# A change to a kernel

A Trainium2 kernel in raw Bass. Each change is traced through the code before it is run; then its result is given, and at the end why.

## The inputs

From the reference program:

~~~python
D_MODEL = 1024
BATCH = 1
SEQ = 256
DEPTH = 1
DEC_BATCH = 8
DEC_SEQ = 1
PAST_LEN = 1024
PAGE_SIZE = 128
ATT_HEADS = 8
ATT_HD = D_MODEL // ATT_HEADS
ATT_W = ATT_HEADS * ATT_HD
ROT_DIM = ATT_HD // 4
ROPE_THETA = 500000.0
MOBA_BLOCK = 256
MOBA_TOPK = 3
Q_BLOCK = 64
ML_HEADS = 4
ML_HD = D_MODEL // ML_HEADS
ML_W = ML_HEADS * ML_HD
ML_CHUNK = 64
EPS = 1e-6
SPLIT_SIZES = (ATT_W, ATT_W, ATT_W, ATT_W, ML_W, ML_W, ML_W, ML_W, ML_W, D_MODEL, D_MODEL, ML_HEADS, ML_HEADS)
PROJ_W = 4 * ATT_W + 5 * ML_W + 2 * D_MODEL + 2 * ML_HEADS
kernel_name = 'moba_mlstm_parallel_hybrid_step'
_drawn_inputs = setup_inputs
def setup_inputs(seed: int = 0) -> dict:
    key = jax.random.key(seed)
    ks = jax.random.split(key, 20)
    n_pages = PAST_LEN // PAGE_SIZE
    n_used = DEC_BATCH * n_pages
    n_pool = (n_used * 5) // 4
    nrm = jax.random.normal
    page_table = jax.random.permutation(ks[0], n_pool)[:n_used].reshape(DEC_BATCH, n_pages).astype(jnp.int32)
    b_gates = jnp.concatenate([0.1 * nrm(ks[1], (DEPTH, ML_HEADS)), 3.0 + 0.5 * nrm(ks[2], (DEPTH, ML_HEADS))], axis=-1)
    return {
        'x_prompt': nrm(ks[3], (BATCH, SEQ, D_MODEL), jnp.float32),
        'x_sample': nrm(ks[4], (DEC_BATCH, DEC_SEQ, D_MODEL), jnp.float32),
        'cache_k': nrm(ks[5], (DEPTH, n_pool, PAGE_SIZE, ATT_HEADS, ATT_HD), jnp.float32),
        'cache_v': nrm(ks[6], (DEPTH, n_pool, PAGE_SIZE, ATT_HEADS, ATT_HD), jnp.float32),
        'page_table': page_table,
        'state_mlstm_C': 0.05 * nrm(ks[7], (DEPTH, DEC_BATCH, ML_HEADS, ML_HD, ML_HD), jnp.float32),
        'state_mlstm_n': 0.1 * nrm(ks[8], (DEPTH, DEC_BATCH, ML_HEADS, ML_HD), jnp.float32),
        'state_mlstm_m': 0.5 * nrm(ks[9], (DEPTH, DEC_BATCH, ML_HEADS), jnp.float32),
        'norm_w': 1.0 + 0.02 * nrm(ks[10], (DEPTH, D_MODEL), jnp.float32),
        'w_in': nrm(ks[11], (DEPTH, D_MODEL, PROJ_W), jnp.float32) * D_MODEL ** -0.5,
        'b_gates': b_gates,
        'q_norm_w': 1.0 + 0.02 * nrm(ks[12], (DEPTH, ATT_HD), jnp.float32),
        'k_norm_w': 1.0 + 0.02 * nrm(ks[13], (DEPTH, ATT_HD), jnp.float32),
        'mh_norm_w': 1.0 + 0.02 * nrm(ks[14], (DEPTH, ML_HD), jnp.float32),
        'w_proj_attn': nrm(ks[15], (DEPTH, ATT_W, D_MODEL), jnp.float32) * ATT_W ** -0.5,
        'w_proj_mlstm': nrm(ks[16], (DEPTH, ML_W, D_MODEL), jnp.float32) * ML_W ** -0.5,
        'w_out': nrm(ks[17], (DEPTH, D_MODEL, D_MODEL), jnp.float32) * D_MODEL ** -0.5,
    }
def setup_inputs(seed=0):
    import zlib
    import numpy as np
    out = dict(_drawn_inputs(seed))
    spreads = {}
    factors = {'cache_k': 3.907,
     'cache_v': 3.163,
     'q_norm_w': 8.0,
     'k_norm_w': 7.568,
     'mh_norm_w': 23.896}
    for name, (base, spread) in spreads.items():
        noise = np.random.default_rng([zlib.crc32(name.encode()), seed]).standard_normal(out[name].shape)
        drawn = base * np.exp(spread * noise) if base else spread * noise
        out[name] = __import__('jax').numpy.asarray(drawn.astype(out[name].dtype))
    for name, factor in factors.items():
        out[name] = (out[name] * factor).astype(out[name].dtype)
    return out
~~~

## The kernel

This version passes the check below. Parts that the changes do not touch are left out, as marked.

~~~python
from contextlib import ExitStack
import numpy as np
import concourse.bass as bass
from concourse import mybir
F32 = mybir.dt.float32
F32R = mybir.dt.float32r
I32 = mybir.dt.int32
ALU = mybir.AluOpType
ACT = mybir.ActivationFunctionType
AX = mybir.AxisListType
ds = bass.ds
P = 128
LO = 32
D = 1024
SEQ = 256
NB = 8
T = SEQ + NB
KC = D // P
HEADS = 8
HD = 128
MH = 4
MHD = 256
EC = MHD // P
PAST = 1024
PAGE = 128
PAGES = PAST // PAGE
BLOCK = 256
PPB = BLOCK // PAGE
NBLK = PAST // BLOCK
TOPK = 3
ROT = HD // 4
THETA = 500000.0
EPS = 1e-6
SCALE = HD ** -0.5
BIG = 1e30
AQ, AK, AV, AZ, MQ, MK, MV, MO, MZ, GA, GM, GATES = (D * i for i in range(12))
GROUPS = [AK, MQ, MK, MV, AV, MO, AZ, MZ]
CHUNKS = 2 * len(GROUPS)
WRAW = 8
WSPLIT = 4
AHEAD = 3
LOW = AHEAD - 1
KSLOTS = 4
VSLOTS = 8
CSLOTS = NB
JOBS = 4
BLANKS = 6
C_ID, C_ONE, C_EPS, C_PICKB, C_FIRST = 0, 128, 256, 257, 288
C_ROT, C_MASK, C_TRIT, C_COS, C_SIN, C_RANK, C_END = (
    288, 416, 800, 928, 928 + T, 928 + 2 * T, 928 + 2 * T + 32)
GW = LO + MH
VG = 4
VW = D // VG
VC = 32
NNEW = MHD + VC
BODY = JOBS * CHUNKS
LAST = BODY + 5 * KC
START, PERIOD = 2, 9
SUMS, SELECT, SHIFT, EXP, VALUES, TOTAL, GATHER = 9, 10, 11, 12, 13, 14, 20
def due(g, lag):
    b, left = divmod(g - START - lag, PERIOD)
    return b if left == 0 and 0 <= b < NB else None
def key_page(g):
    b, pg = divmod(g - START, PERIOD)
    return b * PAGES + pg if 0 <= b < NB and pg < PAGES else None
def value_pair(g):
    for p in range(PAGES // 2):
        b = due(g, VALUES + 2 * p)
        if b is not None:
            return b, p
    return None
class Chain:
    def __init__(self, eng, sem):
        self.eng, self.sem, self.n = eng, sem, 0
    def link(self, ins):
        self.n += 1
        ins.then_inc(self.sem, 1)
        self.eng.wait_ge(self.sem, self.n)
    def step(self, ins):
        self.n += 1
        ins.then_inc(self.sem, 1)
    def join(self):
        self.eng.wait_ge(self.sem, self.n)
def build(nc, a, o):
    ctx = ExitStack()
    with ctx:
        def sb(name, shape, dt=F32):
            return ctx.enter_context(nc.sbuf_tensor(name, shape, dt))
        def sem(name):
            return ctx.enter_context(nc.semaphore(name))
        cst = sb("cst", [P, C_END])
        cols = sb("cols", [P, KC + 2 + EC])
        bg = sb("bg", [GW, 1])
        whi = sb("whi", [P, WSPLIT, KC, P], F32R)
        xn2 = sb("xn2", [P, 2, KC, T], F32R)
        wraw_at = nc.sbuf_base
        wraw = sb("wraw", [P, WRAW, KC, P])
        wlo = nc.alloc_sbuf_tensor_at("wlo", [P, WRAW, KC, P], F32R, offset=wraw_at)
        kpages = sb("kpages", [P, KSLOTS, D])
        vlast_at = nc.sbuf_base + 4 * (VSLOTS - 1) * D
        vpages = sb("vpages", [P, VSLOTS, D])
        qT = sb("qT", [P, HEADS, T])
        mlg = sb("mlg", [P, KC, T])
        mvq = sb("mvq", [P, 2 * MHD])
        vpad = sb("vpad", [P, EC, P + VC // 2])
        ptab = sb("ptab", [1, NB * PAGES], I32)
        qbc_at = nc.sbuf_base
        qbc = sb("qbc", [P, 2, D])
# ... lines 109 to 134 left out
        nnew = sb("nnew", [P, MH, MHD // VG])
        sco = sb("sco", [P, 2, PAGES, HEADS])
        prob = sb("prob", [P, 2, PAGES * HEADS + VC])
        mlg2_at = nc.sbuf_base
        mlg2 = sb("mlg2", [P, 2, KC, T], F32R)
# ... lines 140 to 145 left out
        gmax = sb("gmax", [P, NB, HEADS])
# ... lines 147 to 171 left out
        pj = [ctx.enter_context(nc.psum_tensor(f"pj{i}", [P, 512], F32)) for i in range(2)]
        wk = [ctx.enter_context(nc.psum_tensor(f"wk{i}", [P, 512], F32)) for i in range(4)]
        pa = [ctx.enter_context(nc.psum_tensor(f"pa{i}", [P, 512], F32)) for i in range(2)]
# ... lines 175 to 242 left out
        q_dram = nc.dram_tensor("q_dram", (NB, D), F32, kind="Internal").ap()
        rows_dram = nc.dram_tensor("rows_dram", (MH, 2 * SEQ), F32, kind="Internal").ap()
        block = ctx.enter_context(nc.Block())
        @block.sync
        def _(sp):
            def load_w(n):
                if n >= WRAW:
                    sp.wait_ge(proj, n - WRAW + 1)
                sp.dma_start(wraw[:, n % WRAW].rearrange("p k c -> p (k c)"), a["weights"][n]).then_inc(wload[n % WRAW], 16)
            def load_states(j, h):
                if j:
                    sp.wait_ge(cstore[h], 16 * j)
                sp.dma_start(cslot[:, 2 * h:2 * h + 2].rearrange("p b c e -> p (b c e)"),
                             a["states"][j, :, 2 * h * EC * MHD:2 * (h + 1) * EC * MHD]).then_inc(cload[h], 16)
# ... lines 257 to 272 left out
            for j in range(JOBS):
                for k in range(len(GROUPS)):
                    for half in range(2):
                        load_w(HEADS + CHUNKS * j + 2 * k + half)
                    if k >= 3 and k - 3 < NB // 2:
                        load_states(j, k - 3)
            for m in range(5):
                for c in range(KC):
                    load_w(HEADS + BODY + KC * m + c)
                if m == 3:
                    sp.wait_ge(k_used, KSLOTS + NB * PAGES)
                    sp.dma_start(xres[:, :, :].rearrange("p k t -> p (k t)"), a["tokens"]).then_inc(xres_load, 16)
            for first, last in ((0, 2), (2, 4), (4, 6), (6, 7), (7, 8)):
# ... lines 286 to 297 left out
        def _(pool):
            for odd in range(2):
                pool.memset(prob[:, odd, PAGES * HEADS:], 0.0).then_inc(blank, 1)
            pool.memset(qmask[:, :, :], 0.0).then_inc(blank, 1)
            pool.memset(vpad[:, :, :], 0.0).then_inc(blank, 1)
            pool.dma_start(ptab[:, :], a["page_table"].rearrange("(o b) n -> o (b n)", o=1)).then_inc(table_load, 16)
            pool.wait_ge(table_load, 16)
            def page(cache, tile, s, used):
                phys = pool.value_load(ptab[0:1, ds(s, 1)], min_val=0, max_val=cache.shape[1] - 1)
                pool.wait_ge(used, s + 1)
                src = cache[0, ds(phys, 1)].rearrange("o t h d -> t (o h d)")
                return pool.dma_start(tile, src)
            def keys(s):
                page(a["cache_k"], kpages[:, s % KSLOTS, :], s, k_used).then_inc(kload[s % KSLOTS], 16)
            def values(s):
                page(a["cache_v"], vpages[:, s % VSLOTS, :], s, v_used).then_inc(vload[s % VSLOTS], 16)
            def queries(b):
                if b >= 2:
                    pool.wait_ge(k_used, KSLOTS + PAGES * (b - 1))
                pool.dma_start(qbc[0:1, b % 2, :], q_dram[b:b + 1, :]).then_inc(q_row[b % 2], 16)
            def spread_queries(b):
                pool.wait_ge(q_row[b % 2], 16 * ((b + 1) // 2))
                nc.gpsimd.partition_broadcast(qbc[:, b % 2, :], qbc[0:1, b % 2, :]).then_inc(q_spread, 1)
                pool.wait_ge(q_spread, b + 1)
            def decay_rows(j):
                if j:
                    pool.wait_ge(n_ps, j)
                    pool.wait_ge(va_ready, j)
                    pool.wait_ge(h_ready, j)
                pool.dma_start(wt[0:1, 0:SEQ], rows_dram[j:j + 1, 0:SEQ]).then_inc(row_load, 16)
                pool.dma_start(emt[0:1, :], rows_dram[j:j + 1, SEQ:2 * SEQ]).then_inc(row_load, 16)
            def spread_rows(j):
                pool.wait_ge(row_load, 32 * (j + 1))
                nc.gpsimd.partition_broadcast(wt[:, 0:SEQ], wt[0:1, 0:SEQ]).then_inc(row_spread, 1)
                nc.gpsimd.partition_broadcast(emt, emt[0:1, :]).then_inc(row_spread, 1)
                pool.wait_ge(row_spread, 2 * (j + 1))
            def spread_values(j, c):
                pool.wait_ge(mv_ready, 2 * j + 2)
                if c >= 2:
                    pool.wait_ge(c_ready, NB * j + 2 * (c - 1))
                elif j:
                    pool.wait_ge(c_ready, NB * (j - 1) + 2 * (c + 3))
                nc.gpsimd.partition_broadcast(mvb[:, c % 2, 0:2 * MHD], mvq[c * VC:c * VC + 1, :]).then_inc(v_spread, 1)
                pool.wait_ge(v_spread, VG * j + c + 1)
            pool.wait_ge(proj, 2)
            for s in range(KSLOTS):
                keys(s)
            for s in range(VSLOTS - 1):
                values(s)
            pool.wait_ge(rows_ready, 1)
            pool.dma_start(rows_dram, rows[:, :, :].rearrange("p a t -> p (a t)")).then_inc(row_put, 16)
            pool.wait_ge(row_put, 16)
            decay_rows(0)
            spread_rows(0)
            pool.wait_ge(qs_ready, 2)
            pool.dma_start(q_dram, qs[:, :]).then_inc(q_put, 16)
            nc.gpsimd.partition_broadcast(qbc[:, 0, :], qs[0:1, :]).then_inc(q_spread, 1)
            pool.wait_ge(q_put, 16)
            queries(1)
            pool.wait_ge(q_spread, 1)
            values(VSLOTS - 1)
            for g in range(LAST):
                b = due(g, SELECT)
                if b is not None:
                    pool.wait_ge(mx_ready, b + 1)
                    nc.gpsimd.partition_all_reduce(gmax[:, b, :], mx[:, b % 2, :], P, bass.bass_isa.ReduceOp.max).then_inc(gmax_ready, 1)
                    pool.wait_ge(gmax_ready, b + 1)
                s = key_page(g)
                if s is not None:
                    if s + KSLOTS < NB * PAGES:
                        keys(s + KSLOTS)
                    if s % PAGES == 0 and 2 <= s // PAGES + 1 < NB:
                        queries(s // PAGES + 1)
                    if s % PAGES == 2 and s // PAGES + 1 < NB:
                        spread_queries(s // PAGES + 1)
                pair = value_pair(g)
                if pair is not None:
                    for s in range(pair[0] * PAGES + 2 * pair[1] + VSLOTS, pair[0] * PAGES + 2 * pair[1] + VSLOTS + 2):
                        if s < NB * PAGES:
                            values(s)
                if g < BODY and g % CHUNKS == 10:
                    spread_values(g // CHUNKS, 0)
                    spread_values(g // CHUNKS, 1)
                if g < BODY and g % CHUNKS in (12, 13):
                    spread_values(g // CHUNKS, g % CHUNKS - 10)
                if g % CHUNKS == 13 and g // CHUNKS + 1 < JOBS:
                    decay_rows(g // CHUNKS + 1)
                if g % CHUNKS == 14 and g // CHUNKS + 1 < JOBS:
                    spread_rows(g // CHUNKS + 1)
        @block.tensor
        def _(pe):
            mm = nc.tensor.matmul
            def tr(out, in_, rows_):
                return nc.tensor.transpose(out, in_, ident[0:rows_, 0:rows_])
            pe.wait_ge(blank, 3)
            for _ in range(BLANKS):
                mm(wk[3][:, 0:NB * VC], qmask[:, 0, 0:P], qmask[:, 0, :], start=True, stop=True)
            pe.wait_ge(boot_c, 16)
            for k in (2, 3, 6, 7):
                pe.wait_ge(xsq_dve, k // 4 + 1)
                last = mm(wk[0][:, 0:T], ones, xsq[:, k, :], start=(k == 2), stop=(k == KC - 1))
            last.then_inc(xss_ps, 1)
            pe.wait_ge(boot_g, 32)
            for k in range(KC):
                pe.wait_ge(xn_ready, k + 1)
                last = mm(pa[0][0:GW, 0:T], wg[:, k, :], xT[:, k, :], start=(k == 0), stop=(k == KC - 1))
            last.then_inc(gate_ps, 1)
            def project(bank, n, src, parts=None):
                pe.wait_ge(whi_ready, n + 1)
                q = n % WSPLIT
                if src is mrg2 and parts:
                    pe.wait_ge(wlo_ready, n + 1)
                    for k in range(KC):
                        pe.wait_ge(parts, k + 1)
                        mm(bank[:, 0:T], whi[:, q, k, :], src[:, 0, k, :], start=(k == 0), stop=False)
                        mm(bank[:, 0:T], wlo[:, n % WRAW, k, :], src[:, 0, k, :], start=False, stop=False)
                        last = mm(bank[:, 0:T], whi[:, q, k, :], src[:, 1, k, :], start=False, stop=(k == KC - 1))
                    last.then_inc(proj, 1)
                    return
                if parts:
                    for k in range(KC):
                        pe.wait_ge(xhi_ready, k // 2 + 1)
                        mm(bank[:, 0:T], whi[:, q, k, :], src[:, 0, k, :], start=(k == 0), stop=False)
                    pe.wait_ge(wlo_ready, n + 1)
                    for k in range(KC):
                        mm(bank[:, 0:T], wlo[:, n % WRAW, k, :], src[:, 0, k, :], start=False, stop=False)
                    for k in range(KC):
                        pe.wait_ge(parts, k + 1)
                        last = mm(bank[:, 0:T], whi[:, q, k, :], src[:, 1, k, :], start=False, stop=(k == KC - 1))
                    last.then_inc(proj, 1)
                    return
                for k in range(KC):
                    for g in range(2):
                        mm(bank[:, 0:T], whi[:, q, k, :], src[:, g, k, :], start=(k == 0 and g == 0), stop=False)
                pe.wait_ge(wlo_ready, n + 1)
                for k in range(KC):
                    last = mm(bank[:, 0:T], wlo[:, n % WRAW, k, :], src[:, 0, k, :], start=False, stop=(k == KC - 1))
                last.then_inc(proj, 1)
            def norm_sums(ss, ro, i, src):
                mm(ss[:, 0:T], ones, sq[:, i, :], start=True, stop=True)
                mm(ro[:, 0:T], rot, src, start=True, stop=True).then_inc(norm_ps, 1)
            for h in range(HEADS + 1):
                if h < HEADS:
                    if h >= 2:
                        pe.wait_ge(evac, h - 1)
                    project(pj[h % 2], h, xn2, parts=xlo_ready if h == 0 else None)
                if h >= 1:
                    g = h - 1
# ... lines 446 to 451 left out
            def query_rows(bank, first):
                for h in range(first, first + 4):
                    last = tr(bank[0:NB, (h - first) * P:(h - first + 1) * P], qT[:, h, SEQ:T], P)
                last.then_inc(qs_ps, 1)
            def keys_side(j, i):
                if i in (1, 3):
                    n = i // 2
                    pe.wait_ge(evac, HEADS + j * CHUNKS + n + 1)
                    if n == 0:
                        pe.wait_ge(pT_ready, 2 * j) if j else pe.wait_ge(q_ready, HEADS)
                        pe.wait_ge(attg_ready, 2 * j)
                    else:
                        pe.wait_ge(cn_ready, j) if j else pe.wait_ge(qs_ready, 2)
                        pe.wait_ge(mrs_ready, j + 1)
                    norm_sums(wk[2 * n], wk[2 * n + 1], n, kT[:, n, :])
# ... lines 467 to 495 left out
            def states_side(j, i):
# ... lines 497 to 509 left out
                if i == 8:
# ... lines 511 to 518 left out
                    for half in range(NB // VG):
                        for d in range(EC):
                            for g in range(VG):
# ... lines 522 to 524 left out
                                mm(wk[1][g * VC:(g + 1) * VC, 0:MHD], qmask[:, d, b * VC:(b + 1) * VC], cslot[:, b, d, :],
                                   start=(half == 0 and d == 0), stop=(half == 1 and d == EC - 1))
                    pe.wait_ge(w_ready, j + 1)
                    part = MHD // VG
                    for t in range(2):
                        col = SEQ - 1 if t == 0 else 383
                        for q in range(VG):
                            last = mm(wk[1][q * VC:(q + 1) * VC, NNEW:NNEW + part], wt[:, col:col + 1].broadcast_to([P, VC]),
# ... lines 533 to 549 left out
                    mm(wk[3][:, 0:SEQ], ones, sw[:, 0:SEQ], start=True, stop=False)
                    mm(wk[3][:, P:SEQ], ones, sw[:, SEQ:384], start=False, stop=True).then_inc(den_ps, 1)
                    for e in range(EC):
                        mm(wk[1][:, e * SEQ:(e + 1) * SEQ], mv_nat[:, 0, e * P:(e + 1) * P], sw[:, 0:SEQ], start=True, stop=False)
                        last = mm(wk[1][:, e * SEQ + P:(e + 1) * SEQ], mv_nat[:, 1, e * P:(e + 1) * P], sw[:, SEQ:384],
                                  start=False, stop=True)
                    last.then_inc(num_ps, 1)
                if i == 11:
                    pe.wait_ge(va_ready, j + 1)
                    pe.wait_ge(vnat_ready, j + 1)
                    for d in range(EC):
                        for t in range(2):
                            last = mm(wk[2][:, d * MHD:(d + 1) * MHD], mk_nat[:, t, d * P:(d + 1) * P], va[:, t, :],
                                      start=(t == 0), stop=(t == 1))
                    last.then_inc(cn_ps, 1)
                if i == 14:
                    pe.wait_ge(hst_read, j + 1)
                    pe.wait_ge(sqh_ready, j + 1)
                    for e in range(EC):
                        last = mm(wk[3][:, 0:T], ones, sq[:, e, :], start=(e == 0), stop=(e == 1))
                    last.then_inc(mln_ps, 1)
            def cache_side(g):
                b = due(g, SUMS)
                if b is not None:
                    pe.wait_ge(k_used, KSLOTS + PAGES * (b + 1))
                    pe.wait_ge(g_read, b)
                    mm(page_sums[b % 2], ones, sco[:, b % 2].rearrange("p a h -> p (a h)"), start=True, stop=True).then_inc(g_ps, 1)
                pair = value_pair(g)
                if pair is not None:
                    b = pair[0]
                    if pair[1] == 0:
                        pe.wait_ge(prob_ready, b + 1)
                        pe.wait_ge(accr_ready, b)
                    for pg in (2 * pair[1], 2 * pair[1] + 1):
                        s = b * PAGES + pg
                        pe.wait_ge(vload[s % VSLOTS], 16 * (s // VSLOTS + 1))
                        for q in range(VG):
                            first = pg * HEADS + q * (HEADS // VG)
                            last = mm(pv[q * VC:(q + 1) * VC, 0:VW], prob[:, b % 2, first:first + VC],
                                      vpages[:, s % VSLOTS, q * VW:(q + 1) * VW], start=(pg == 0), stop=(pg == PAGES - 1))
                        last.then_inc(v_used, 1)
            def beside(g):
                if g == 0:
                    pe.wait_ge(q_ready, HEADS)
                    query_rows(pa[1], 0)
                    query_rows(wk[2], 4)
                    pe.wait_ge(rows_ready, 1)
                    for t in range(2):
                        tr(pa[0][:, t * MH:(t + 1) * MH], gr[:, 2, t * P:(t + 1) * P], MH)
                    tr(pa[0][0:NB, 2 * MH:3 * MH], gr[:, 0, SEQ:T], MH)
                    tr(pa[0][0:NB, 3 * MH:4 * MH], gr[:, 1, SEQ:T], MH).then_inc(gtr_ps, 1)
                if g == 5:
                    pe.wait_ge(gexp_ready, 1)
                    mm(pa[0][:, 64:64 + 96], ones[0:NB, 0:P], gexp[:, :, :].rearrange("p a b -> p (a b)"), start=True, stop=True)\
                        .then_inc(bcg_ps, 1)
                keys_side(g // CHUNKS, g % CHUNKS)
                states_side(g // CHUNKS, g % CHUNKS)
                cache_side(g)
            for g in range(BODY):
                pe.wait_ge(evac, HEADS + g - 1)
                project(pj[g % 2], HEADS + g, xn2)
# ... lines 611 to 616 left out
            def sample_tokens():
                pe.wait_ge(ep_dve, 1)
                mm(wk[0][:, 0:64], ones, epi[:, 0, :], start=True, stop=True).then_inc(ep_ps, 1)
            def sample_totals():
                pe.wait_ge(l_read, NB)
                pe.wait_ge(ep_dve, 3)
                mm(wk[0][:, 0:64], ones, lsum[:, :, :].rearrange("p b h -> p (b h)"), start=True, stop=True).then_inc(l_ps, 1)
            def sample_values():
                pe.wait_ge(acc_put, 32 * NB)
                pe.wait_ge(mrs_ready, JOBS + 1)
                tr(wk[3][:, 0:64], arow[:, :], HEADS * NB).then_inc(acc_ps, 1)
            for i in range(5 * KC):
                m, c = i // KC, i % KC
                if i < 2:
                    pe.wait_ge(evac, HEADS + BODY - 1 + i)
                elif i == 2:
                    pe.wait_ge(attg_ready, 2 * JOBS)
                elif i == 3:
                    pe.wait_ge(cn_ready, JOBS)
                    pe.wait_ge(pT_ready, 2 * JOBS)
                else:
                    b = i - 4
                    pe.wait_ge(*((sg_ready, b + 1) if b < 2 * KC else (ywk, b - 2 * KC + 1) if b < 4 * KC else (ep_y, b - 4 * KC + 1)))
                if c == 0 and m == 2:
                    pe.wait_ge(a2_lo, 2)
                if c == 0 and m == 3:
                    pe.wait_ge(a2_lo, 5)
                project(banks[i % 4], HEADS + BODY + i, (xn2, xn2, mlg2, att2, mrg2)[m], parts=mrg_lo if i == 4 * KC else None)
                if i == 3:
                    sample_tokens()
                if i == 18:
                    sample_totals()
                cache_side(BODY + i)
                if i == 22:
                    sample_values()
        @block.scalar
        def _(act):
            A = nc.scalar.activation
            ch = Chain(act, act_step)
            act.sem_inc(mrs_ready, 1)
            for part in (1, 3):
                act.dma_start(xT[:, 2 * part:2 * part + 2, :].rearrange("p k t -> p (k t)"),
                              a["tokens"][:, 2 * part * T:2 * (part + 1) * T]).then_inc(boot_x[part], 16)
            nc.scalar.preload_act_table_set("natural_log_exp_and_others")
            for half in range(2):
                act.wait_ge(boot_x[2 * half], 16)
                part = slice(4 * half, 4 * half + 2)
                A(xsq[:, part], xT[:, part], ACT.Square).then_inc(xsq_act, 1)
            act.wait_ge(boot_c, 16)
            act.wait_ge(xss_ps, 1)
            ch.link(A(rs[:, 0, :], wk[0][:, 0:T], ACT.Ln, scale=1.0 / D, bias=epsc))
            A(rs[:, 0, :], rs[:, 0, :], ACT.Exp, scale=-0.5).then_inc(xrs, 1)
            def split_hi(n):
                act.wait_ge(wload[n % WRAW], 16 * (n // WRAW + 1))
                if n >= WSPLIT:
                    act.wait_ge(proj, n + 1 - WSPLIT)
                A(whi[:, n % WSPLIT], wraw[:, n % WRAW], ACT.Copy).then_inc(whi_ready, 1)
            split_hi(0)
# ... lines 675 to 682 left out
            def head_copy(n, dst, w, i):
                act.wait_ge(proj, n + 1)
                A(dst, pj[n % 2][:, 0:T], ACT.Copy, scale=w)
                A(sq[:, i, :], pj[n % 2][:, 0:T], ACT.Square).then_inc(evac, 1)
            def inv_rms(ss, dst, width):
                ch.link(A(dst, ss, ACT.Ln, scale=1.0 / width, bias=epsc))
                return A(dst, dst, ACT.Exp, scale=-0.5)
            for h in range(HEADS + 1):
                if h == 0:
# ... lines 692 to 702 left out
                if h >= 1:
# ... lines 704 to 707 left out
                    inv_rms(wk[2 * (g % 2)][:, 0:T], rs[:, g % 2, :], HD).then_inc(rs_ready, 1)
            def fade_states(j, pair):
                act.wait_ge(qc_ps, j + 1)
                for b in (2 * pair, 2 * pair + 1):
                    A(cslot[:, b], cslot[:, b], ACT.Copy, scale=bcg[:, 0, j, b:b + 1]).then_inc(fade_ready, 1)
            def store_states(j, h):
                act.wait_ge(c_ready, NB * j + 2 * h + 2)
                act.dma_start(o["C_s"][j, :, 2 * h * EC * MHD:2 * (h + 1) * EC * MHD],
                              cslot[:, 2 * h:2 * h + 2].rearrange("p b c e -> p (b c e)")).then_inc(cstore[h], 16)
            def cache_probs(b):
                act.wait_ge(pm_ready, b + 1)
                A(probs[:, b % 2], probs[:, b % 2], ACT.Exp, scale=SCALE).then_inc(prob_ready, 1)
            def gather(b):
                act.wait_ge(v_used, VSLOTS + PAGES * (b + 1))
                act.wait_ge(acc_put, 32 * b)
                A(accr[:, :], pv[:, 0:VW], ACT.Copy).then_inc(accr_ready, 1)
            def put_rows(b):
                act.wait_ge(accr_ready, b + 1)
                for odd in range(2):
                    act.dma_start(arow[ds(NB * odd + b, VG, step=2 * NB), :], accr[ds(odd, VG, step=VC), odd * HD:(odd + 1) * HD]).then_inc(acc_put, 16)
            def output_gate(j):
                act.wait_ge(evac, HEADS + (j + 1) * CHUNKS)
                A(zraw[:, 1], zraw[:, 1], ACT.Silu).then_inc(sig_ready, 1)
                act.wait_ge(mln_ps, j + 1)
                act.wait_ge(mlg_ready, j)
                inv_rms(wk[3][:, 0:T], mrs[:, :], MHD).then_inc(mrs_ready, 1)
            for g in range(BODY):
# ... lines 735 to 789 left out
                if i in (13, 15):
                    fade_states(j, 2 if i == 13 else 3)
                if i == 14:
                    act.wait_ge(hmo_ready, j + 1)
                    A(sq[:, :, :], hT[:, :, :], ACT.Square).then_inc(sqh_ready, 1)
                    act.wait_ge(evac, n)
                    A(zraw[:, 0], zraw[:, 0], ACT.Silu).then_inc(sig_ready, 1)
                b = due(g, EXP)
                if b is not None:
                    cache_probs(b)
                b = due(g, GATHER)
                if b is not None:
                    gather(b)
                if i < 2:
                    act.wait_ge(st_k, 16 * j)
                    act.wait_ge(mln_ps, j)
                    head_copy(n, kT[:, i, :], qkw[:, 1:2], i)
                else:
                    dst = (mqT, mkT, rawT, vT)[i // 2 - 1][:, i % 2, :] if i < 10 else zraw[:, (2, 0, 1)[i // 2 - 5], i % 2, :]
                    act.wait_ge(proj, n + 1)
                    if i in (6, 7):
                        A(vpad[:, i - 6, ds(0, NB, step=VC // 2)], pj[n % 2][:, SEQ:T], ACT.Copy)
                    A(dst, pj[n % 2][:, 0:T], ACT.Copy, scale=MHD ** -0.5 if i // 2 == 2 else 1.0).then_inc(evac, 1)
                split_hi(n + AHEAD)
                b = due(g, GATHER)
                if b is not None:
                    put_rows(b)
                if i == 1:
# ... lines 818 to 821 left out
                    A(wt[:, SEQ:384], wt[:, SEQ:384], ACT.Exp, bias=u[1]).then_inc(w_ready, 1)
                if i == 0 and j:
                    output_gate(j - 1)
                if g == 1:
# ... lines 826 to 836 left out
                if i in (13, 14):
                    store_states(j, i - 13)
                if i == 0 and j:
                    store_states(j - 1, 2)
                if i == 1 and j:
                    store_states(j - 1, 3)
            banks = [pj[0], pj[1], wk[1], wk[2]]
            for i in range(5 * KC):
# ... lines 845 to 849 left out
                    output_gate(JOBS - 1)
                    store_states(JOBS - 1, 2)
                if i == 1:
                    store_states(JOBS - 1, 3)
                b = due(BODY + i, EXP)
                if b is not None:
                    cache_probs(b)
                b = due(BODY + i, GATHER)
                if b is not None:
                    gather(b)
                if b is not None:
                    put_rows(b)
                if i in (3, 5):
                    for s in cstore:
                        act.wait_ge(s, 16 * JOBS)
                    act.wait_ge(mlg_ready, JOBS)
                    part = slice(0, 4) if i == 3 else slice(4, 8)
                    A(mlg2[:, 0, part], mlg[:, part, :], ACT.Copy).then_inc(a2_hi, 1)
                if i == 5:
                    act.wait_ge(ep_dve, 1)
                    act.dma_start(o["k_s"], kTs[:, :, :].rearrange("p h b -> p (h b)")).then_inc(st_misc, 16)
                    act.dma_start(o["v_s"], vTs[:, :, :].rearrange("p h b -> p (h b)")).then_inc(st_misc, 16)
                    act.wait_ge(nso_ready, JOBS)
                    act.dma_start(o["n_s"], nT[:, :, :, :].rearrange("p j c b -> p (j c b)")).then_inc(st_ns, 16)
                    act.wait_ge(n_ready, JOBS)
                    act.dma_start(o["n_p"], nnew[ds(0, VG, step=VC), :, :].rearrange("p j c -> p (j c)")).then_inc(st_n, 16)
                    act.wait_ge(st_k, 16 * JOBS)
                if i == 14:
                    act.wait_ge(ep_dve, 3)
                    A(epi[:, 4:6, :], epi[:, 4:6, :], ACT.Exp, scale=SCALE).then_inc(ep_act, 1)
                if i in (16, 17):
                    act.wait_ge(proj, HEADS + BODY + 2 * KC)
                    part = slice(0, 4) if i == 16 else slice(4, 8)
                    A(att2[:, 0, part, 0:SEQ], qT[:, part, 0:SEQ], ACT.Copy).then_inc(a2_hi, 1)
                if m < 2:
                    act.wait_ge(proj, n + 1)
                    A((sga, sgm)[m][:, c, :], banks[i % 4][:, 0:T], ACT.Sigmoid).then_inc(sg_ready, 1)
                elif m == 3:
                    act.wait_ge(ywk, KC + c + 1)
                    A(mrg2[:, 0, c, :], sgm[:, c, :], ACT.Copy).then_inc(mrg_hi, 1)
        @block.vector
        def _(dve):
            V = nc.vector
            ch = Chain(dve, dve_step)
            def split_lo(n):
                dve.wait_ge(whi_ready, n + 1)
                V.tensor_tensor(wlo[:, n % WRAW], wraw[:, n % WRAW], whi[:, n % WSPLIT], ALU.subtract).then_inc(wlo_ready, 1)
            dve.sem_inc(v_used, VSLOTS)
            for half in range(2):
                dve.wait_ge(boot_x[2 * half + 1], 16)
                part = slice(4 * half + 2, 4 * half + 4)
                ch.link(V.tensor_tensor(xsq[:, part], xT[:, part], xT[:, part], ALU.mult))
                dve.wait_ge(xsq_act, half + 1)
                V.tensor_tensor(xsq[:, part], xsq[:, part], xsq[:, 4 * half:4 * half + 2], ALU.add).then_inc(xsq_dve, 1)
            dve.wait_ge(boot, 16)
            dve.wait_ge(xrs, 1)
            dve.sem_inc(k_used, KSLOTS)
            def x_lo(p):
                dve.wait_ge(xhi_ready, p + 1)
                V.tensor_tensor(xn2[:, 1, 2 * p:2 * p + 2, :], xT[:, 2 * p:2 * p + 2, :], xn2[:, 0, 2 * p:2 * p + 2, :],
                                ALU.subtract).then_inc(xlo_ready, 2)
# ... lines 911 to 917 left out
            dve.wait_ge(blank, 4)
            ch.step(V.memset(gpad[:, NBLK:, :], 3.0e38))
            ch.step(V.memset(pairs[:, :, 0:NBLK - 1, :], 0.0))
            dve.wait_ge(gate_raw, 2)
            V.scalar_tensor_tensor(out=gr[:, 3, :], in0=gr[:, 1, :], scalar=-1.0, in1=gr[:, 1, :], op0=ALU.mult, op1=ALU.min).then_inc(gate_e, 1)
            for n in range(1, AHEAD):
                split_lo(n)
            def rope_norm(x, r, ro, done):
                ch.step(V.tensor_tensor(hT[:, 0, :], ro[:, 0:T], sin, ALU.mult))
                ch.link(V.tensor_tensor(x, x, cos, ALU.mult))
                ch.link(V.tensor_tensor(x, x, hT[:, 0, :], ALU.add))
                V.tensor_tensor(x, x, r, ALU.mult).then_inc(done, 1)
            for h in range(HEADS):
                if h + AHEAD < HEADS + LOW:
                    split_lo(h + AHEAD)
                if h == 1:
                    dve.wait_ge(gate_ln, 1)
                    ch.link(V.tensor_scalar(gr[:, 1, :], gr[:, 1, :], 0.0, None, ALU.min))
                    ch.link(V.tensor_tensor(gr[:, 1, :], gr[:, 1, :], gr[:, 3, :], ALU.subtract))
                    ch.link(V.tensor_tensor_scan(gr[:, 3, 0:SEQ], ones[0:MH, 0:1].broadcast_to([MH, SEQ]), gr[:, 1, 0:SEQ], 0.0, ALU.mult, ALU.add))
# ... lines 938 to 941 left out
                if h == 3:
                    ch.step(V.tensor_scalar(rows[:, 0, :], gr[:, 5, 0:SEQ], -1.0, None, ALU.mult))
                    ch.link(V.tensor_scalar(rows[:, 1, :], gr[:, 4, 0:SEQ], -1.0, None, ALU.mult))
                    dve.sem_inc(rows_ready, 1)
                dve.wait_ge(boot_r, 16)
# ... lines 947 to 949 left out
                dve.wait_ge(q_ready, h + 1)
            ch.step(V.tensor_copy(qTs[:, :, :], qT[:, :, SEQ:T]))
            def opening(g):
                if g == 0:
# ... lines 954 to 957 left out
                    dve.wait_ge(gtr_ps, 1)
                    ch.step(V.tensor_copy(uT[:, :, :], pa[0][:, 0:2 * MH]))
                    ch.link(V.tensor_copy(gN[:, 0:2, :], pa[0][0:NB, 2 * MH:4 * MH]))
                    dve.wait_ge(boot_n, 32)
                    ch.link(V.tensor_tensor(gN[:, 2, :], gN[:, 1, :], mstate[:, :], ALU.add))
                    ch.link(V.tensor_tensor(msnew[:, :], gN[:, 2, :], gN[:, 0, :], ALU.max))
                    ch.step(V.tensor_tensor(gN[:, 3, :], gN[:, 2, :], msnew[:, :], ALU.subtract))
                    ch.step(V.tensor_tensor(gN[:, 4, :], gN[:, 0, :], msnew[:, :], ALU.subtract))
                    V.tensor_scalar(gN[:, 5, :], msnew[:, :], -1.0, None, ALU.mult).then_inc(wN_in, 1)
                if g == 2:
                    dve.wait_ge(wN_ready, 1)
# ... lines 969 to 974 left out
            def score_page(s):
                b, pg = s // PAGES, s % PAGES
                if pg == 0:
                    dve.wait_ge(q_spread, b + 1)
                dve.wait_ge(kload[s % KSLOTS], 16 * (s // KSLOTS + 1))
                for h in range(HEADS):
                    k = kpages[:, s % KSLOTS, h * HD:(h + 1) * HD]
                    last = V.tensor_tensor_reduce(k, k, qbc[:, b % 2, h * HD:(h + 1) * HD], 1.0, 0.0, ALU.mult, ALU.add,
                                                  sco[:, b % 2, pg, h:h + 1])
                last.then_inc(k_used, 1)
# ... lines 985 to 997 left out
            def cache_side(g):
                b = due(g, SELECT)
                if b is not None:
                    select(b)
                b = due(g, SHIFT)
                if b is not None:
                    dve.wait_ge(gmax_ready, b + 1)
                    if b >= 2:
                        dve.wait_ge(l_read, b - 1)
                        dve.wait_ge(v_used, VSLOTS + PAGES * (b - 1))
                    V.tensor_tensor(probs[:, b % 2], sco[:, b % 2],
                                    gmax[:, b, :].unsqueeze(1).broadcast_to([P, PAGES, HEADS]), ALU.subtract).then_inc(pm_ready, 1)
                b = due(g, TOTAL)
                if b is not None:
                    dve.wait_ge(prob_ready, b + 1)
                    V.tensor_reduce(lsum[:, b, :], probs[:, b % 2].rearrange("p a h -> p h a"), AX.X, ALU.add).then_inc(l_read, 1)
# ... lines 1014 to 1044 left out
            def new_states(j, bs):
                for b in bs:
                    dve.wait_ge(fade_ready, NB * j + b + 1)
                    dve.wait_ge(v_spread, VG * j + b // 2 + 1)
                    row = mvb[:, b // 2 % 2, b % 2 * MHD:(b % 2 + 1) * MHD]
                    for d in range(EC):
                        last = V.scalar_tensor_tensor(out=cslot[:, b, d, :], in0=row, scalar=kc[:, d, b:b + 1], in1=cslot[:, b, d, :],
                                                      op0=ALU.mult, op1=ALU.add)
                    last.then_inc(c_ready, 1)
            def states_side(j, i):
# ... lines 1055 to 1087 left out
                if i == 11:
# ... lines 1089 to 1100 left out
                    dve.wait_ge(hst_read, j + 1)
                    ch.step(V.tensor_tensor(hT[:, :, SEQ:T], hT[:, :, SEQ:T], svt[:, :, :], ALU.add))
                if i == 12:
                    new_states(j, (0, 1))
# ... lines 1105 to 1112 left out
            def round_end(j):
                new_states(j, (6, 7))
            def round_close(j):
                dve.wait_ge(sig_ready, 3 * j + 3)
                dve.wait_ge(mrs_ready, j + 2)
                dve.wait_ge(hmo_ready, j + 1)
                for e in range(EC):
                    ch.step(V.scalar_tensor_tensor(out=hT[:, e, :], in0=hT[:, e, :], scalar=mhw[:, e:e + 1], in1=mrs[:, :],
                                                   op0=ALU.mult, op1=ALU.mult))
                ch.join()
                V.tensor_tensor(mlg[:, 2 * j:2 * j + 2, :], hT[:, :, :], zraw[:, 1], ALU.mult).then_inc(mlg_ready, 1)
            for g in range(BODY):
# ... lines 1125 to 1132 left out
                if i:
                    split_lo(HEADS + g + LOW)
                if i == 1 and j:
                    round_close(j - 1)
                keys_side(j, i)
                if key_page(g) is not None:
                    score_page(key_page(g))
            E = [epi[:, i, :].rearrange("p (h b) -> p h b", h=HEADS) for i in range(8)]
            hb = "p b h -> p h b"
            def token_scores():
                dve.wait_ge(ep_ps, 1)
                ch.link(V.tensor_copy(E[1], wk[0][:, 0:64].rearrange("p (h b) -> p h b", h=HEADS)))
                ch.link(V.tensor_tensor(E[2], E[1], gmax[:, :, :].rearrange(hb), ALU.max))
                ch.step(V.tensor_tensor(E[4], gmax[:, :, :].rearrange(hb), E[2], ALU.subtract))
                ch.link(V.tensor_tensor(E[5], E[1], E[2], ALU.subtract))
                dve.sem_inc(ep_dve, 2)
            def merged_samples():
                dve.wait_ge(ep_act, 1)
                dve.wait_ge(l_ps, 1)
                ch.link(V.tensor_tensor(E[6], wk[0][:, 0:64].rearrange("p (b h) -> p h b", b=NB), E[4], ALU.mult))
                ch.link(V.tensor_tensor(E[6], E[6], E[5], ALU.add))
                ch.step(V.tensor_tensor(E[3], vTs[:, :, :], E[5], ALU.mult))
                ch.link(V.reciprocal(E[6], E[6]))
            def merged_values():
                dve.wait_ge(acc_ps, 1)
                ch.link(V.tensor_tensor(E[7], wk[3][:, 0:64].rearrange("p (h b) -> p h b", h=HEADS), E[4], ALU.mult))
                ch.link(V.tensor_tensor(E[7], E[7], E[3], ALU.add))
                ch.link(V.tensor_tensor(E[7], E[7], E[6], ALU.mult))
                ch.link(V.tensor_tensor(qT[:, :, SEQ:T], qT[:, :, SEQ:T], E[7], ALU.mult))
                ch.link(V.tensor_copy(att2[:, 0, :, SEQ:T], qT[:, :, SEQ:T]))
                V.tensor_tensor(att2[:, 1, :, SEQ:T], qT[:, :, SEQ:T], att2[:, 0, :, SEQ:T], ALU.subtract).then_inc(a2_lo, 1)
            banks = [pj[0], pj[1], wk[1], wk[2]]
            for i in range(5 * KC + 1):
                m, c = i // KC, i % KC
                if i + LOW < 5 * KC:
                    split_lo(HEADS + BODY + i + LOW)
                if 3 * KC < i <= 4 * KC:
                    k = i - 3 * KC - 1
                    dve.wait_ge(mrg_hi, k + 1)
                    V.tensor_tensor(mrg2[:, 1, k, :], sgm[:, k, :], mrg2[:, 0, k, :], ALU.subtract).then_inc(mrg_lo, 1)
                if i == 0:
                    round_end(JOBS - 1)
                if i == 1:
                    round_close(JOBS - 1)
                if i == 2:
                    V.tensor_tensor(E[0], qTs[:, :, :], kTs[:, :, :], ALU.mult).then_inc(ep_dve, 1)
                cache_side(BODY + i)
                if key_page(BODY + i) is not None:
                    score_page(key_page(BODY + i))
                if i == 23:
                    merged_values()
                if i == 12:
                    token_scores()
                if i in (4, 6):
                    part = slice(0, 4) if i == 4 else slice(4, 8)
                    dve.wait_ge(a2_hi, i // 2 - 1)
                    V.tensor_tensor(mlg2[:, 1, part], mlg[:, part, :], mlg2[:, 0, part], ALU.subtract).then_inc(a2_lo, 1)
                if i in (17, 18):
                    part = slice(0, 4) if i == 17 else slice(4, 8)
                    dve.wait_ge(a2_hi, i - 14)
                    V.tensor_tensor(att2[:, 1, part, 0:SEQ], qT[:, part, 0:SEQ], att2[:, 0, part, 0:SEQ], ALU.subtract).then_inc(a2_lo, 1)
                if m == 2:
                    dve.wait_ge(proj, HEADS + BODY + i + 1)
                    dve.wait_ge(sg_ready, KC + c + 1)
                    V.tensor_tensor(sgm[:, c, :], banks[i % 4][:, 0:T], sgm[:, c, :], ALU.mult).then_inc(ywk, 1)
                elif m == 3:
                    dve.wait_ge(proj, HEADS + BODY + i + 1)
                    ch.link(V.tensor_tensor(sga[:, c, :], banks[i % 4][:, 0:T], sga[:, c, :], ALU.mult))
                    V.tensor_tensor(sgm[:, c, :], sga[:, c, :], sgm[:, c, :], ALU.add).then_inc(ywk, 1)
                if i == 21:
                    merged_samples()
                if i > 4 * KC:
                    c = i - 4 * KC - 1
                    dve.wait_ge(proj, HEADS + BODY + i)
                    if c == 0:
                        dve.wait_ge(xres_load, 16)
                    V.tensor_tensor(yout[:, c, :], banks[(i - 1) % 4][:, 0:T], xres[:, c, :], ALU.add).then_inc(ep_y, 1)
def two_sided(x):
    out = np.zeros((x.shape[0], GW), np.float32)
    out[:, 0:MH], out[:, LO:GW] = x[:, 0:MH], x[:, MH:2 * MH]
    return out
def constants():
    c = np.zeros((P, C_END), np.float32)
# ... lines 1216 to 1221 left out
    r = np.arange(P)
    later = np.where(r[None, :] <= r[:, None], 0.0, -BIG)
    c[:, C_MASK:C_MASK + P] = later
    c[:, C_MASK + SEQ:C_MASK + 384] = later
    c[:, C_TRIT:C_TRIT + P] = later.T
    pos = np.concatenate([np.arange(SEQ), np.full(NB, PAST)]).astype(np.float32)
    inv = (THETA ** (-(np.arange(half, dtype=np.float64) * 2.0) / ROT)).astype(np.float32)
    ang = (inv[:, None] * pos[None, :]).astype(np.float64)
    c[:, C_COS:C_COS + T] = 1.0
    for s in range(2):
        c[s * half:(s + 1) * half, C_COS:C_COS + T] = np.cos(ang)
        c[s * half:(s + 1) * half, C_SIN:C_SIN + T] = np.sin(ang)
    c[:, C_RANK:C_RANK + 32] = 2 * BIG * (TOPK - 0.5 - np.repeat(np.arange(NBLK)[::-1], HEADS))[None, :]
    c[:, C_EPS] = EPS
    for b in range(NB):
        c[VC * (b % VG) + b // VG, C_PICKB + b] = 1.0
    return c
_INS = ["cache_k", "cache_v", "page_table", "state_mlstm_m"]
_OUTS = [("y", (P, KC * T)), ("k_p", (JOBS, P, 2, SEQ)), ("v_p", (JOBS, P, 2 * 256)),
# ... lines 1241 to 1243 left out
def weight_chunks(w_in, w_proj_mlstm, w_proj_attn, w_out):
    cuts = [w_in[:, AQ + 256 * n:AQ + 256 * (n + 1)] for n in range(4)]
    cuts += [w_in[:, g + 256 * j:g + 256 * (j + 1)] for j in range(JOBS) for g in GROUPS]
    for w in (w_in[:, GA:GA + D], w_in[:, GM:GM + D], w_proj_mlstm, w_proj_attn, w_out):
        cuts += [w[:, 256 * n:256 * (n + 1)] for n in range(4)]
    return np.concatenate([c.reshape(KC, P, 2, P).transpose(2, 1, 0, 3).reshape(2, P, KC * P) for c in cuts])
def kernel(**inputs):
    import concourse.bacc as _bacc
# ... lines 1252 to 1254 left out
    for name in _INS:
        x = np.ascontiguousarray(inputs[name])
        arrays[f"in_{name}"] = x
        a[name] = nc.dram_tensor(f"in_{name}", x.shape, mybir.dt.from_np(x.dtype), kind="ExternalInput").ap()
    def cols(name):
        return np.ascontiguousarray(inputs[name]).reshape(-1, P).T
    w_in = np.ascontiguousarray(inputs["w_in"])[0]
    C = np.ascontiguousarray(inputs["state_mlstm_C"])[0].reshape(NB, MH, EC, P, MHD)
# ... lines 1263 to 1273 left out
    for name, x in laid_out.items():
        x = np.ascontiguousarray(x)
        arrays[f"in_{name}"] = x
        a[name] = nc.dram_tensor(f"in_{name}", x.shape, F32, kind="ExternalInput").ap()
    for name, shape in _OUTS:
        o[name] = nc.dram_tensor(f"out_{name}", shape, F32, kind="ExternalOutput").ap()
# ... lines 1280 to 1294 left out
~~~

## The check

Each version is built for the chip and then run in the instruction-level simulator with its race detector on. The run must end, and the outputs must be finite and agree with the reference within bounds. A version can fail by a data race, a semaphore race, a deadlock, NaN or inf, wrong values, a read of memory that it has not written, or a refusal by the build. The simulator fills memory that was never written with NaN and refuses most reads of bytes that still belong to an earlier tile.

## Change 1, to the kernel above

~~~diff
--- before.py
+++ after.py
@@ -55,20 +55,30 @@
 NNEW = MHD + VC
 BODY = JOBS * CHUNKS
 LAST = BODY + 5 * KC
-START, PERIOD = 2, 9
-SUMS, SELECT, SHIFT, EXP, VALUES, TOTAL, GATHER = 9, 10, 11, 12, 13, 14, 20
-def due(g, lag):
-    b, left = divmod(g - START - lag, PERIOD)
-    return b if left == 0 and 0 <= b < NB else None
+STARTS = [2 + 10 * b for b in range(NB)]
+SUMS, SELECT, SHIFT, EXP, TOTAL, GATHER = range(6)
+LAGS = [(9, 10, 11, 12, 14, 20)] * (NB - 1) + [(8, 9, 10, 10, 11, 13)]
+VISITS = [(13, 17)] * (NB - 2) + [(13, 14), (11, 12)]
+VISIT = PAGES // 2
+LOADS = [[14 + p for p in range(PAGES)]] * (NB - 2) + [[14 + p // 2 for p in range(PAGES)]]
+def due(g, step):
+    for b in range(NB):
+        if g == STARTS[b] + LAGS[b][step]:
+            return b
+    return None
 def key_page(g):
-    b, pg = divmod(g - START, PERIOD)
-    return b * PAGES + pg if 0 <= b < NB and pg < PAGES else None
-def value_pair(g):
-    for p in range(PAGES // 2):
-        b = due(g, VALUES + 2 * p)
-        if b is not None:
-            return b, p
+    for b in range(NB):
+        if STARTS[b] <= g < STARTS[b] + PAGES:
+            return b * PAGES + g - STARTS[b]
     return None
+def value_visit(g):
+    for b in range(NB):
+        for p, lag in enumerate(VISITS[b]):
+            if g == STARTS[b] + lag:
+                return b, p
+    return None
+def value_loads(g):
+    return [(b + 1) * PAGES + p for b in range(NB - 1) for p in range(PAGES) if g == STARTS[b] + LOADS[b][p]]
 class Chain:
     def __init__(self, eng, sem):
         self.eng, self.sem, self.n = eng, sem, 0
@@ -370,11 +380,8 @@
                         queries(s // PAGES + 1)
                     if s % PAGES == 2 and s // PAGES + 1 < NB:
                         spread_queries(s // PAGES + 1)
-                pair = value_pair(g)
-                if pair is not None:
-                    for s in range(pair[0] * PAGES + 2 * pair[1] + VSLOTS, pair[0] * PAGES + 2 * pair[1] + VSLOTS + 2):
-                        if s < NB * PAGES:
-                            values(s)
+                for s in value_loads(g):
+                    values(s)
                 if g < BODY and g % CHUNKS == 10:
                     spread_values(g // CHUNKS, 0)
                     spread_values(g // CHUNKS, 1)
@@ -574,13 +581,13 @@
                     pe.wait_ge(k_used, KSLOTS + PAGES * (b + 1))
                     pe.wait_ge(g_read, b)
                     mm(page_sums[b % 2], ones, sco[:, b % 2].rearrange("p a h -> p (a h)"), start=True, stop=True).then_inc(g_ps, 1)
-                pair = value_pair(g)
-                if pair is not None:
-                    b = pair[0]
-                    if pair[1] == 0:
+                visit = value_visit(g)
+                if visit is not None:
+                    b = visit[0]
+                    if visit[1] == 0:
                         pe.wait_ge(prob_ready, b + 1)
                         pe.wait_ge(accr_ready, b)
-                    for pg in (2 * pair[1], 2 * pair[1] + 1):
+                    for pg in range(VISIT * visit[1], VISIT * (visit[1] + 1)):
                         s = b * PAGES + pg
                         pe.wait_ge(vload[s % VSLOTS], 16 * (s // VSLOTS + 1))
                         for q in range(VG):
@@ -644,7 +651,7 @@
                 project(banks[i % 4], HEADS + BODY + i, (xn2, xn2, mlg2, att2, mrg2)[m], parts=mrg_lo if i == 4 * KC else None)
                 if i == 3:
                     sample_tokens()
-                if i == 18:
+                if i == 20:
                     sample_totals()
                 cache_side(BODY + i)
                 if i == 22:
~~~

### Trace

1. The diff, hunk by hunk.
 - Schedule constants: `START, PERIOD` become `STARTS = [2 + 10 * b ...]`. One lag per step becomes `LAGS`, with a separate last row. `VISITS` and `LOADS` replace `VALUES`. `due`, `key_page`, `value_visit` and `value_loads` are rewritten. These place touches of kpages, qbc, sco, mx, gmax, prob, vpages, pv, accr and lsum.
 - GpSimd: value loads come from `value_loads(g)`. This touches the vpages slots, `vload` and `v_used`.
 - TensorE: value matmuls are done in two visits of four pages. This touches pv, prob, `prob_ready`, `accr_ready` and `v_used`.
 - TensorE: `sample_totals` moves from i == 18 to i == 20. This touches wk[0], lsum, `l_read`, `ep_dve` and `l_ps`.

2. The new schedule in numbers, with BODY = 64 and LAST = 64 + 40 = 104.
 - b = 0: start 2, keys g = 2..9, SUMS 11, SELECT 12, SHIFT 13, EXP 14, TOTAL 16, GATHER 22, visits 15 and 19.
 - b = 3: start 32, SELECT 42, SHIFT 43, visits 45 and 49, GATHER 52.
 - b = 6: start 62, SUMS 71, SELECT 72, SHIFT 73, EXP 74, TOTAL 76, GATHER 82, visits 75 and 76.
 - b = 7: start 72, keys 72..79, SUMS 80, SELECT 81, SHIFT 82, EXP 82, TOTAL 83, GATHER 85, visits 83 and 84.
 In tail indices i = g - 64, sample 7 has its last key at i = 15, SELECT at 17, SHIFT and EXP at 18, TOTAL at 19 and GATHER at 21. Before the change, sample 7 started at 2 + 63 = 65, so SELECT was at g = 75 (i = 11) and SHIFT at g = 76 (i = 12).

3. Do the value loads keep their slots apart? For b = 0, pages 8..15 are issued at g = 16..23. `values(8)` waits `v_used` >= 9. The start gives 8, and page 0 adds one at g = 15 on TensorE. `values(12)` at g = 20 waits for 13, which page 4 supplies at g = 19. For b = 6, pages 56..63 go out in pairs at g = 76..79, and `values(60)` at g = 78 waits for 61, supplied by page 52 in the visit at g = 76. `LOADS` has 6 + 1 = 7 rows and the loop runs over `range(NB - 1)`, so no index is out of range and pages 8..63 are each loaded once. `pool.wait_ge(used, s + 1)` closes it.

4. Do the visits cover all pages with the right start and stop? Visit 0 takes `range(0, 4)` and visit 1 takes `range(4, 8)`. `start=(pg == 0)` and `stop=(pg == PAGES - 1)` still fall on pages 0 and 7. pv is reused by b + 1 only after `accr_ready` >= b + 1. For b = 7 at g = 83 that means 7, which ScalarE gives at g = 82 in `gather(6)`. That gather waits `v_used` >= 8 + 56 = 64, reached at g = 76. No cycle appears.

5. SHIFT and EXP of sample 7 share g = 82: can they lock? ScalarE at i = 18 waits `pm_ready` >= 8. VectorE first does `split_lo` for chunk i = 20 and then SHIFT, which waits `gmax_ready` >= 8. GpSimd gives that at g = 81 after `mx_ready` >= 8, from `select(7)` at g = 81 on VectorE. The body issues `split_hi(n + AHEAD)`. The tail's `split_hi` calls are in left-out lines, and with the same distance chunk 20 would come at i = 17. Nothing printed makes VectorE wait for something ScalarE does later than that EXP.

6. The probability buffer: SHIFT of b waits `l_read` >= b - 1 and `v_used` >= 8 + 8(b - 1). For b = 7 that means `l_read` 6 (TOTAL of b = 5 at g = 66) and `v_used` 56 (visits of b = 5 at 65 and 69). Both come earlier, so the wait holds and does not block for long.

7. `sample_totals` at i = 20 waits `l_read` >= 8. TOTAL of b = 7 runs on VectorE at i = 19 after `prob_ready` >= 8, given at i = 18. `project` at i = 20 needs `ywk` >= 1, given at i = 16. VectorE's `merged_samples` at i = 21 waits `l_ps`, which comes before the project of i = 21 is done. The overwrite of wk[0] is held by `pe.wait_ge(ep_dve, 3)`, after the `token_scores` read. At the old i = 18, `l_read` 8 would need VectorE i = 19, whose path includes proj of i = 18 and, before that, nothing from i = 19. The move is at least harmless.

8. The last rows: `gather(7)` at i = 21 waits `v_used` >= 72, given at g = 84, and `put_rows(7)` brings `acc_put` to 256. `sample_values` at i = 22 waits `32 * NB` = 256, and `merged_values` follows on VectorE at i = 23. This ordering closes.

9. Which readers of per-sample results have fixed tail positions? `lsum` was moved. `token_scores` was not: it is still called under `if i == 12:` on VectorE. It reads `gmax[:, :, :].rearrange(hb)` twice, all eight samples. Is gmax[:, 7] written by then? Its only printed writer is GpSimd's `partition_all_reduce(gmax[:, b, :], mx[:, b % 2, :], ...)` under `due(g, SELECT)`, which for b = 7 is now g = 81. GpSimd waits there for `mx_ready` >= 8, which depends on the keys of sample 7, scored at g = 72..79. `token_scores` runs at g = 76, when only pages 56..60 have been scored.

10. Could any wait delay `token_scores` long enough? It waits only `ep_ps` >= 1, from `sample_tokens` at i = 3. The last `gmax_ready` wait before it is SHIFT of b = 6 at g = 73, value 7. Formerly SHIFT of b = 7 sat in `cache_side` of the same i = 12, just ahead, and supplied value 8. No delay can help anyway: VectorE itself must issue `select(7)` at i = 17, after `token_scores`. The body of `select` is left out, but its call is fixed by `due(g, SELECT)` in `cache_side`. The read precedes the write on every schedule.

11. Is there an initial value in gmax? The printed memsets by GpSimd are prob tails, qmask and vpad, together the four `blank` increments. The VectorE ones printed are gpad and pairs. gmax is a plain `sb` tensor, and left-out allocation lines show no fill. The bytes of gmax[:, 7, :] therefore hold the NaN fill.

12. What follows: `E[4] = gmax - E[2]` has NaN in sample 7's columns whatever the max does with NaN. ScalarE's `Exp` on `epi[:, 4:6, :]` keeps it. E[6] and E[7] multiply by E[4], qT's sample column takes it, and att2 feeds the projection into sgm and y. The later GpSimd write is ordered behind the read through `mx_ready`, so a data race is not the natural report for this pair.

13. Another risk: score_page(63) is now at i = 15, while att2 is written at i = 16 behind `proj` only. Whether att2 overlays kpages or qbc is in left-out lines, so this stays open.

14. Weighing: the value loads, visits, prob reuse and tail totals close. The certain fault is `token_scores` at i = 12 reading gmax of sample 7, written only after i = 17. It is an unwritten read whose visible effect is NaN in E[4] and then in y. A flag on the read itself, or a race from an unseen overlay, is second. The forecast is a failure by NaN.

Verdict before the run: it produces NaN or inf (chance of passing: 4 in 100).

### Result

The version read memory that it had not written, or went out of bounds.

~~~text
RuntimeError: Attempt to read data for sbuf tensor gmax (id: 55) accessed memory that's partially uninitialized
~~~

## Trying a fix

Step 9 found it: the uninitialised tensor `gmax` in the message is column 7, read by `token_scores` at i == 12. Repair needs the call after SHIFT's `gmax_ready` wait at i = 18, and ScalarE's `ep_dve` wait at i == 14 must move too, or it locks.

~~~diff
--- before.py
+++ after.py
@@ -882,5 +882,5 @@
                     act.dma_start(o["n_p"], nnew[ds(0, VG, step=VC), :, :].rearrange("p j c -> p (j c)")).then_inc(st_n, 16)
                     act.wait_ge(st_k, 16 * JOBS)
-                if i == 14:
+                if i == 18:
                     act.wait_ge(ep_dve, 3)
                     A(epi[:, 4:6, :], epi[:, 4:6, :], ACT.Exp, scale=SCALE).then_inc(ep_act, 1)
@@ -1189,5 +1189,5 @@
                 if i == 23:
                     merged_values()
-                if i == 12:
+                if i == 18:
                     token_scores()
                 if i in (4, 6):
~~~

At i = 18 VectorE has waited for `gmax_ready` 8 in SHIFT before `token_scores` reads. ScalarE gives `prob_ready` 8 before its wait for `ep_dve` 3, and `sample_totals` at i = 20 and `merged_samples` at i = 21 still come later. wk[0] must now hold the token sums until i = 18, and `att2` may overlay something that the later keys still use; its `proj` wait suggests xn2. A left-out line could still hide a second fault. Chance of passing: 83 in 100.

The patched version passed the check.

The run confirms that the two moved calls close the fault and lock nothing in the simulator; the patched version was not run on a chip. It cures the fault and keeps the change whole. It gives up the early place of `token_scores` and of ScalarE's Exp, six and four indices before. No run tested either hunk alone. The forecast's remark that `att2` may lie over xn2 was a guess at left-out lines.

## Why change 1 failed

The deciding rule comes from the check: a version can fail by a read of memory that it has not written. In the passing kernel sample 7's SHIFT fell at g = 76. `cache_side` ran it just before `token_scores()`, so its wait for count 8 protected the read.

The lock that the try names, had ScalarE's Exp stayed at `i == 14`, would close at VectorE's i = 17 at the latest: it waits there for `a2_hi` 3, which ScalarE gives only at its i = 16. If the left-out tail `split_hi` keeps the distance `AHEAD`, VectorE would already stop at i = 16, where `split_lo` needs chunk 18, which ScalarE would split at its i = 15. That was not run.

A chip would be harmed: by the code's order the read precedes the write on every schedule, so sample 7 would use whatever bytes its part of the tensor held instead of its maxima.

The trace in hindsight. The trace had the cause right and the symptom wrong. Steps 9 to 11 decided it. Step 14 is false in "a failure by NaN": the run stopped at the unwritten read, which that step ranked second, so the NaN path of step 12 was never reached. Step 11 rested partly on left-out allocation lines, and the message bears it out. Step 10 used the unseen body of `select` for its `mx_ready` increment; only the place of its call is printed. Steps 5 and 13 also leaned on left-out lines. The patched version keeps those schedules and shows neither a deadlock nor a race in the simulator, which says nothing about the chip.

To carry over. When a pipelined schedule is stretched, list every reader of the per-sample results that sits at a fixed index, and check that the wait for the last sample, often another step's wait in the same trip, still comes before it. When such a reader moves, check also that each engine waiting for its result can wait at its own index.
